# A change to a kernel

A Trainium2 kernel in Tile. Each change is traced through the code before it is run; then its result is given, and at the end why.

## The inputs

From the reference program:

~~~python
D_MODEL = 1024
BATCH = 1
SEQ = 2048
DEPTH = 1
CHUNK = 64
D_MIX = D_MODEL
SWA_HEAD_DIM = 64
SWA_HEADS = (D_MIX // 2) // SWA_HEAD_DIM
SWA_KV_HEADS = 2
SWA_WIDTH = SWA_HEADS * SWA_HEAD_DIM
SWA_KV_WIDTH = SWA_KV_HEADS * SWA_HEAD_DIM
WINDOW = 128
WINDOW_CHUNKS = WINDOW // CHUNK
HGRN_HEAD_DIM = 128
HGRN_WIDTH = D_MIX - SWA_WIDTH
HGRN_HEADS = HGRN_WIDTH // HGRN_HEAD_DIM
IN_SIZES = (SWA_WIDTH, SWA_KV_WIDTH, SWA_KV_WIDTH,
            HGRN_WIDTH, HGRN_WIDTH, HGRN_WIDTH, HGRN_WIDTH)
D_IN = sum(IN_SIZES)
IN_SPLITS = [int(v) for v in np.cumsum(IN_SIZES)[:-1]]
MEM_LEN = 256
XATTN_HEADS = 4
XATTN_HEAD_DIM = D_MODEL // XATTN_HEADS
D_FF = ((8 * D_MODEL // 3 + 255) // 256) * 256
RMS_EPS = 1e-6
NEG_INF = -1e30
kernel_name = "hymba_swa_sink_hgrn2_xattn_layer"
_drawn_inputs = setup_inputs
def setup_inputs(seed: int = 0) -> dict:
    key = jax.random.key(seed)
    ks = jax.random.split(key, 24)
    f32 = jnp.float32
    def nrm(k, shape, scale):
        return jax.random.normal(k, shape, f32) * scale
    def gain(k, shape):
        return 1.0 + 0.05 * jax.random.normal(k, shape, f32)
    return {
        "x": nrm(ks[0], (BATCH, SEQ, D_MODEL), 1.0),
        "mem": nrm(ks[1], (BATCH, MEM_LEN, D_MODEL), 1.0),
        "w_in": nrm(ks[2], (DEPTH, D_MODEL, D_IN), D_MODEL ** -0.5),
        "sinks": nrm(ks[3], (DEPTH, SWA_HEADS), 0.5),
        "hgrn_lb": nrm(ks[4], (DEPTH + 1, HGRN_WIDTH), 0.1),
        "hgrn_onorm": gain(ks[5], (DEPTH, HGRN_HEAD_DIM)),
        "w_out": nrm(ks[6], (DEPTH, D_MIX, D_MODEL), D_MIX ** -0.5),
        "g_mix_pre": gain(ks[7], (DEPTH, D_MODEL)),
        "g_mix_post": gain(ks[8], (DEPTH, D_MODEL)),
        "g_mem": gain(ks[9], (DEPTH, D_MODEL)),
        "g_x_pre": gain(ks[10], (DEPTH, D_MODEL)),
        "g_x_post": gain(ks[11], (DEPTH, D_MODEL)),
        "wq_x": nrm(ks[12], (DEPTH, D_MODEL, D_MODEL), D_MODEL ** -0.5),
        "wk_x": nrm(ks[13], (DEPTH, D_MODEL, D_MODEL), D_MODEL ** -0.5),
        "wv_x": nrm(ks[14], (DEPTH, D_MODEL, D_MODEL), D_MODEL ** -0.5),
        "wo_x": nrm(ks[15], (DEPTH, D_MODEL, D_MODEL), D_MODEL ** -0.5),
        "g_ffn_pre": gain(ks[16], (DEPTH, D_MODEL)),
        "g_ffn_post": gain(ks[17], (DEPTH, D_MODEL)),
        "w_gate": nrm(ks[18], (DEPTH, D_MODEL, D_FF), D_MODEL ** -0.5),
        "w_up": nrm(ks[19], (DEPTH, D_MODEL, D_FF), D_MODEL ** -0.5),
        "w_down": nrm(ks[20], (DEPTH, D_FF, D_MODEL), D_FF ** -0.5),
    }
def setup_inputs(seed=0):
    import zlib
    import numpy as np
    out = dict(_drawn_inputs(seed))
    spreads = {}
    factors = {'sinks': 8.0, 'hgrn_lb': 5.468}
    for name, (base, spread) in spreads.items():
        noise = np.random.default_rng([zlib.crc32(name.encode()), seed]).standard_normal(out[name].shape)
        drawn = base * np.exp(spread * noise) if base else spread * noise
        out[name] = __import__('jax').numpy.asarray(drawn.astype(out[name].dtype))
    for name, factor in factors.items():
        out[name] = (out[name] * factor).astype(out[name].dtype)
    return out
~~~

## The kernel

This version passes the check below. Parts that the changes do not touch are left out, as marked.

~~~python
import numpy as np
import concourse.bacc as _bacc
import concourse.bass as bass
import concourse.tile as tile
from concourse import bass_utils, mybir
from concourse.masks import make_identity
F32 = mybir.dt.float32
F32R = mybir.dt.float32r
I32 = mybir.dt.int32
AF = mybir.ActivationFunctionType
ALU = mybir.AluOpType
AX = mybir.AxisListType
P = 128
T = 2048
D = 1024
M = 256
DIN = 2816
DFF = 2816
KT = D // P
NFF = DFF // P
NB = 2
TB = T // NB
NPB = TB // P
NT = T // P
EPS = 1e-6
BIG = 1e30
C_KA, C_VA, C_QH, C_FH, C_IH, C_GH = 512, 640, 768, 1280, 1792, 2304
def f32(ap):
    return ap.bitcast(F32)
class Layer:
    def __init__(self, tc, I, out):
        self.tc = tc
        self.nc = tc.nc
        self.I = I
        self.out = out
    def small(self, role, w=1):
        self._n += 1
        return self.sm.tile([P, w], F32, tag=role, name=f"{role}_{self._n}")
    def io_tile(self, tag):
        self._n += 1
        return self.io.tile([P, D], F32, tag=tag, name=f"{tag}_{self._n}", bufs=3 if tag == "x" else 2)
    def bank(self, kind):
        self._n += 1
        return self.psum.tile([P, 512], F32, tag=kind, name=f"ps{kind}_{self._n}", bufs=self.banks[kind])
    def load(self, dst, src):
        self.nc.sync.dma_start(dst, src)
    def store(self, dst, src):
        self.nc.sync.dma_start(dst, src)
    def gain(self, ap):
        self._n += 1
        g = self.gp.tile([P, D], F32, tag="g", name=f"g_{self._n}")
        self.load(g, ap[0:1, :].broadcast_to([P, D]))
        return g
    def rstd(self, parts, n, role):
        nc = self.nc
        v = self.small(role + "_v")
        if len(parts) == 2:
            nc.gpsimd.tensor_scalar(v, parts[0], parts[1], 1.0 / n, ALU.add, ALU.mult)
            w = self.small(role + "_w")
            nc.gpsimd.tensor_scalar(w, v, EPS, None, ALU.add)
# ... lines 61 to 66 left out
    def pre_norm(self, h, g):
        nc = self.nc
        u = self.io_tile("u")
        ss = self.small("n_s")
        nc.scalar.activation(u, h, AF.Square, accum_out=ss)
        r = self.rstd([ss], D, "n")
        nc.vector.scalar_tensor_tensor(u, h, r, g, ALU.mult, ALU.mult)
        return u
    def transpose_split(self, u, hi_of, lo_of, kinds="sh"):
        nc = self.nc
        for q in range(2):
            ps = self.bank(kinds[q])
            for j in range(4):
                k = 4 * q + j
                nc.tensor.transpose(ps[:, j * P:(j + 1) * P], u[:, k * P:(k + 1) * P], self.ident)
            pv = ps.rearrange("p (j t) -> p j t", j=4)
            nc.scalar.activation(hi_of(q), pv, AF.Copy)
            nc.vector.tensor_tensor(lo_of(q), pv, f32(hi_of(q)), ALU.subtract)
    def post_norm(self, banks, g, res, dst, t):
        nc = self.nc
        ss = self.small("p_s", 2)
        for q in range(2):
            nc.scalar.activation(t[:, q * 512:(q + 1) * 512], banks[q], AF.Square, accum_out=ss[:, q:q + 1])
        r = self.rstd([ss[:, 0:1], ss[:, 1:2]], D, "p")
        for q in range(2):
            sl = slice(q * 512, (q + 1) * 512)
            nc.vector.scalar_tensor_tensor(t[:, sl], banks[q], r, g[:, sl], ALU.mult, ALU.mult)
        nc.gpsimd.tensor_tensor(t, t, res, ALU.add)
        self.store(dst, t)
    def raw_tile(self):
        self._n += 1
        return self.wp.tile([P, D], F32, tag="raw", name=f"raw_{self._n}", bufs=2)
    def split_tiles(self):
        self._n += 1
        hi = self.wp.tile([P, D], F32R, tag="hi", name=f"whi_{self._n}", bufs=2)
        lo = self.wp.tile([P, D], F32R, tag="lo", name=f"wlo_{self._n}", bufs=2)
        return hi, lo
    def split(self, raw, hi, lo):
        nc = self.nc
        nc.gpsimd.tensor_scalar(hi, raw, 1.0, 1.0, ALU.mult, ALU.mult)
        nc.vector.tensor_tensor(lo, raw, f32(hi), ALU.subtract)
    def wcols(self, w, c0):
        raw = self.raw_tile()
        self.load(raw.rearrange("p (k c) -> p k c", k=KT), w[:, c0:c0 + P].rearrange("(k p) c -> p k c", p=P))
        hi, lo = self.split_tiles()
        self.split(raw, hi, lo)
        return (hi.rearrange("p (k c) -> p k c", k=KT), lo.rearrange("p (k c) -> p k c", k=KT))
    def wrows(self, w, r0):
        raw = self.raw_tile()
        self.load(raw, w[r0:r0 + P, :])
        hi, lo = self.split_tiles()
        self.split(raw, hi, lo)
        return hi, lo
    def mm3(self, ps, pairs):
        nc = self.nc
        n = len(pairs)
        for i, ((ah, al), (bh, bl)) in enumerate(pairs):
            nc.tensor.matmul(ps, ah, bh, start=(i == 0), stop=False)
            nc.tensor.matmul(ps, ah, bl, start=False, stop=False)
            nc.tensor.matmul(ps, al, bh, start=False, stop=(i == n - 1))
    def mm3_pair(self, banks, pairs):
        nc = self.nc
        n = len(pairs)
        for i, ((ah, al), (bh, bl)) in enumerate(pairs):
            for q in range(2):
                sl = slice(q * 512, (q + 1) * 512)
                nc.tensor.matmul(banks[q], ah, bh[:, sl], start=(i == 0), stop=False)
                nc.tensor.matmul(banks[q], ah, bl[:, sl], start=False, stop=False)
                nc.tensor.matmul(banks[q], al, bh[:, sl], start=False, stop=(i == n - 1))
    def run(self):
        tc, nc, I = self.tc, self.nc, self.I
        self._n = 0
        PS = bass.MemoryType.PSUM
        kw = dict(reuse_waits="tile")
        self.z_d = tc.dram_tile([DIN, T], F32, name="z_d")
        self.y_d = tc.dram_tile([NT, P, KT, P], F32, name="y_d")
        self.h1_d = tc.dram_tile([T, D], F32, name="h1_d")
        self.h2_d = tc.dram_tile([T, D], F32, name="h2_d")
        self.qk_d = tc.dram_tile([D, D], F32, name="qk_d")
        self.vo_d = tc.dram_tile([D, D], F32, name="vo_d")
        with (
            tc.tile_pool(name="cst", bufs=1) as self.cst,
            tc.tile_pool(name="sm", bufs=3, **kw) as self.sm,
            tc.tile_pool(name="gp", bufs=2, **kw) as self.gp,
            tc.tile_pool(name="big", bufs=4, **kw) as self.big,
            tc.tile_pool(name="wp", bufs=3, **kw) as self.wp,
            tc.tile_pool(name="io", bufs=2, **kw) as self.io,
        ):
            self.consts()
            us = [[] for _ in range(NB)]
            wt = []
            uf = [[] for _ in range(NB)]
            def norm(b, s):
                self.norm_half(I["x"], b, s, self.g_mix, us[b], "sh")
            def nxt(b, s):
                if b + 1 < NB:
                    norm(b + 1, s)
                else:
                    self.out_weights(s, wt)
            psum = tc.tile_pool(name="ps1", bufs=1, space=PS, **kw)
            self.psum, self.banks = psum.__enter__(), {"g": 2, "s": 3, "h": 3}
            with tc.tile_pool(name="mc", bufs=1, **kw) as self.mc:
                self.mix_consts()
                with tc.tile_pool(name="xp", bufs=1, **kw) as self.ph:
# ... lines 171 to 173 left out
                    for i in range(14):
                        next(cols)
                        for _ in range(2 if i % 3 else 3):
                            next(side, None)
                    for _ in side:
                        pass
                with tc.tile_pool(name="ap", bufs=1, **kw) as self.ph:
                    self.zero_tiles()
                    self.swa(0)
                    for _ in cols:
                        pass
                    nxt(0, 1)
                    cols = self.in_proj(1, us[1], lambda: nxt(1, 0), None)
                    for n in range(NPB - 1):
                        self.swa(n + 1)
                        self.hgrn(n)
                    self.hgrn(NPB - 1)
                    for i in range(6):
                        next(cols)
                    for n in range(NPB):
                        next(cols)
                        self.swa(NPB + n)
                    for _ in cols:
                        pass
                    nxt(1, 1)
                    for n in range(NPB, NT):
                        self.hgrn(n)
            with tc.tile_pool(name="cp", bufs=1, **kw) as self.ph:
                self.out_then_cross(wt, psum, uf)
            with tc.tile_pool(name="fp", bufs=1, **kw) as self.ph:
                self.ffn(uf)
            self.psum_pool.__exit__(None, None, None)
    def consts(self):
        nc = self.nc
        self.ident = self.cst.tile([P, P], F32, name="ident")
        make_identity(nc, self.ident)
        self.mhalf = self.cst.tile([P, 8], F32, name="mhalf")
        nc.vector.memset(self.mhalf, -0.5)
    def fold_cross(self):
        nc, ph = self.nc, self.ph
        g = self.gain(self.I["g_mem"])
        mT = [ph.tile([P, KT, M], F32R, name=f"mT{i}") for i in range(2)]
        kT = [ph.tile([P, KT, M], F32R, name=f"kT{i}") for i in range(2)]
        vT = [ph.tile([P, KT, M], F32R, name=f"vT{i}") for i in range(2)]
        def raw_tile():
            self._n += 1
            return ph.tile([P, D], F32, tag="xr", name=f"xr_{self._n}", bufs=2)
        def split_tiles():
            self._n += 1
            return [ph.tile([P, D], F32R, tag=t, name=f"{t}_{self._n}", bufs=2) for t in ("xh", "xl")]
# ... lines 224 to 285 left out
    def mix_consts(self):
        nc, ph = self.nc, self.mc
        I = self.I
        self.g_mix = self.gain(I["g_mix_pre"])
        lb = ph.tile([P, 2, 4], F32, name="lb")
        self.load(lb, I["hgrn_lb"].rearrange("r (h p) -> p r h", p=P))
        d = self.small("mc", 4)
        nc.gpsimd.tensor_tensor(d, lb[:, 0, :], lb[:, 1, :], ALU.subtract)
        t = self.small("mc", 4)
        nc.scalar.activation(t, d, AF.Tanh, scale=0.5)
        self.fa = ph.tile([P, 4], F32, name="fa")
        self.fb = ph.tile([P, 4], F32, name="fb")
        nc.vector.tensor_scalar(self.fa, t, 0.25, 0.75, ALU.mult, ALU.add)
        nc.vector.tensor_scalar(self.fb, t, -0.25, 0.25, ALU.mult, ALU.add)
        self.sink = ph.tile([P, 8], F32, name="sink")
        self.load(self.sink, I["sinks"][0:1, :].broadcast_to([P, 8]))
        self.nsink = ph.tile([P, 8], F32, name="nsink")
        nc.vector.tensor_scalar_mul(self.nsink, self.sink, -1.0)
        on = ph.tile([P, 1], F32, name="on_raw")
        self.load(on, I["hgrn_onorm"].rearrange("r p -> p r"))
        self.onorm = ph.tile([P, 1], F32, name="onorm")
        nc.vector.tensor_scalar_mul(self.onorm, on, 0.5)
        self.wmask = ph.tile([P, M], F32, name="wmask")
        nc.vector.memset(self.wmask, 0.0)
        nc.vector.memset(self.wmask[0:64, 192:256], BIG)
        nc.vector.memset(self.wmask[64:128, 0:64], BIG)
        self.reset = ph.tile([P, 8, 64], F32, name="reset")
        nc.vector.memset(self.reset, 1.0)
        nc.vector.memset(self.reset[:, :, 0:1], 0.0)
        cm = self.io.tile([P, P], F32, tag="u", name="cm", bufs=2)
        nc.vector.memset(cm, 1.0)
        nc.gpsimd.affine_select(cm, cm, [[1, P]], ALU.is_ge, 0.0, base=0, channel_multiplier=-1)
        nc.vector.memset(cm[0:64, 64:128], 0.0)
        self.cmask = ph.tile([P, P], I32, name="cmask")
        nc.vector.tensor_copy(self.cmask, cm)
        self.dl = ph.tile([P, 4, T // 64 + 1], F32, name="dl")
        nc.vector.memset(self.dl[:, :, 0:1], 0.0)
        self.G = ph.tile([P, NT, 4, 2], F32, name="G")
    def zero_tiles(self):
        nc, ph = self.nc, self.ph
        self.atz, self.kz = [], []
        for i in range(2):
            a = ph.tile([P, 4, P], F32, name=f"atz{i}")
            nc.gpsimd.memset(a, 0.0)
            self.atz.append(a)
        for i in range(2):
            a = ph.tile([P, 4, P], F32, name=f"kz{i}")
            nc.gpsimd.memset(a, 0.0)
            self.kz.append(a)
        self.vst_prev = None
        self.W = ph.tile([P, 4, P], F32, tag="W", name="W0", bufs=3)
        nc.gpsimd.memset(self.W, 0.0)
    def norm_half(self, src, b, s, g, u, kinds):
        hi = self.big.tile([P, KT, 512], F32R, tag="big", name=f"uh{self._n}")
        lo = self.big.tile([P, KT, 512], F32R, tag="big", name=f"ul{self._n}")
        for t in range(4):
            x = self.io_tile("x")
            r0 = b * TB + s * 512 + t * P
            self.load(x, src[r0:r0 + P, :])
            n = self.pre_norm(x, g)
            o = t * P
            self.transpose_split(n, lambda q: hi[:, 4 * q:4 * q + 4, o:o + P],
                                 lambda q: lo[:, 4 * q:4 * q + 4, o:o + P], kinds)
        u.append((hi, lo))
    def in_proj(self, b, u, mid, first):
        order = [4, 5, 0, 1, 2, 3]
        for h in range(4):
            order += [10 + h, 6 + h]
        order += range(14, 22)
        e1 = None
        for c in order[:-2]:
            e1 = self.in_cols(b, u, [c], e1, first)
            first = None
            yield
        self.in_cols(b, u, order[-2:], None, mid)
    def in_cols(self, b, u, cols, e1, mid=None):
        nc = self.nc
        w = [self.wcols(self.I["w_in"], c * P) for c in cols]
# ... lines 364 to 394 left out
    def decays(self, b, h, f):
        nc = self.nc
        NCB = TB // 64
# ... lines 398 to 404 left out
        b16 = e2.rearrange("p (c t) -> p c t", t=64)
        mid = self.small("d_mid", NCB)
        nc.gpsimd.tensor_scalar(mid, b16[:, :, 31], 1.0, 1.0, ALU.mult, ALU.mult)
        nc.gpsimd.tensor_tensor(b16, b16, mid.unsqueeze(2).broadcast_to([P, NCB, 64]), ALU.subtract)
        nc.gpsimd.tensor_scalar(self.dl[:, h, b * NCB + 1:(b + 1) * NCB + 1], b16[:, :, 63], 1.0, 1.0,
                                ALU.mult, ALU.mult)
        gs = self.small("d_g", NCB)
        nc.gpsimd.tensor_tensor(gs, mid, self.dl[:, h, b * NCB:(b + 1) * NCB], ALU.add)
        nc.scalar.activation(self.G[:, b * NPB:(b + 1) * NPB, h, :], gs.rearrange("p (n c) -> p n c", c=2), AF.Exp)
        nc.scalar.activation(e1, e2, AF.Exp)
        nc.scalar.activation(e2, e2, AF.Exp, scale=-1.0)
        nc.vector.scalar_tensor_tensor(f, f, 1.0, e2, ALU.subtract, ALU.mult)
        return e1
    def swa(self, n):
        nc, ph = self.nc, self.ph
        t0 = n * P
        z = self.z_d
        nk = 2 if n else 1
        qd = ph.tile([P, 8, P], F32, tag="qd", name=f"qd{n}")
        qsrc = z[0:512, t0:t0 + P].rearrange("(h d) t -> d h t", d=64)
        self.load(qd[0:64], qsrc)
        self.load(qd[64:128], qsrc)
        qs = ph.tile([P, 8, P], F32R, tag="qs", name=f"qs{n}")
        nc.scalar.activation(qs, qd, AF.Copy)
        nc.vector.tensor_tensor(qs[64:128], qd[64:128], f32(qs[64:128]), ALU.subtract)
        kr = ph.tile([P, 2, M], F32, tag="kr", name=f"kr{n}")
        kl = ph.tile([P, 2, M], F32R, tag="kl", name=f"kl{n}")
        kh = ph.tile([P, 2, M], F32R, tag="kh", name=f"kh{n}")
        o = M - nk * P
        ksrc = z[C_KA:C_VA, t0 + P - nk * P:t0 + P].rearrange("(g d) t -> d g t", d=64)
        self.load(kr[0:64, :, o:], ksrc)
        self.load(kr[64:128, :, o:], ksrc)
        self.split(kr[:, :, o:], kh[:, :, o:], kl[:, :, o:])
        vr = ph.tile([P, P], F32, tag="vr", name=f"vr{n}", bufs=2)
        self.load(vr, z[C_VA:C_QH, t0:t0 + P])
        pv = self.bank("s")
        nc.tensor.transpose(pv[:, 0:P], vr, self.ident)
        vst = ph.tile([P, 2, P], F32R, tag="vst", name=f"vst{n}", bufs=3)
        nc.scalar.activation(vst[:, 0, 0:64], pv[:, 0:64], AF.Copy)
        nc.scalar.activation(vst[:, 1, 64:128], pv[:, 64:128], AF.Copy)
        nc.vector.tensor_tensor(vst[:, 0, 64:128], pv[:, 0:64], f32(vst[:, 0, 0:64]), ALU.subtract)
        nc.vector.tensor_tensor(vst[:, 1, 0:64], pv[:, 64:128], f32(vst[:, 1, 64:128]), ALU.subtract)
        vs = [vst] if nk == 1 else [self.vst_prev, vst]
        self.vst_prev = vst
        mn = self.small("w_mn", 8)
        den = self.small("w_den", 8)
        S = []
        for g in range(2):
            s = ph.tile([P, 4, M], F32, tag="S", name=f"S{n}_{g}", bufs=2)
            S.append(s)
            for i2 in range(2):
                ps = self.bank("s")
                for r in range(2):
                    h = 4 * g + 2 * i2 + r
                    pr = ps[:, r * M + o:(r + 1) * M]
                    nc.tensor.matmul(pr, qs[:, h, :], kh[:, g, o:], start=True, stop=False)
                    nc.tensor.matmul(pr, qs[:, h, :], kl[:, g, o:], start=False, stop=True)
                for r in range(2):
                    i = 2 * i2 + r
                    h = 4 * g + i
                    nc.vector.tensor_tensor_reduce(
                        out=s[:, i, o:], in0=ps[:, r * M + o:(r + 1) * M], in1=self.wmask[:, o:],
                        op0=ALU.add, op1=ALU.min, scale=1.0, scalar=self.nsink[:, h:h + 1],
                        accum_out=mn[:, h:h + 1])
                    nc.scalar.activation(s[:, i, o:], s[:, i, o:], AF.Exp, bias=mn[:, h:h + 1], scale=-1.0,
                                         accum_out=den[:, h:h + 1])
        se = self.small("w_se", 8)
        nc.gpsimd.tensor_tensor(se, self.sink, mn, ALU.add)
        nc.scalar.activation(se, se, AF.Exp)
        dn = self.small("w_dn", 8)
        nc.gpsimd.tensor_tensor(dn, den, se, ALU.add)
        rd = self.small("w_rd", 8)
        nc.vector.reciprocal(rd, dn)
        ys = ph.tile([P, 4, P], F32, tag="ys", name=f"ys{n}")
        for g in range(2):
            for i in range(4):
                nc.vector.tensor_scalar_mul(S[g][:, i, o:], S[g][:, i, o:], rd[:, 4 * g + i:4 * g + i + 1])
            th = ph.tile([P, 2, 512], F32R, tag="pth", name=f"pth{n}_{g}", bufs=2)
            tl = ph.tile([P, 2, 512], F32R, tag="ptl", name=f"ptl{n}_{g}")
            for kb in range(nk):
                ps = self.bank("s")
                for i in range(4):
                    nc.tensor.transpose(ps[:, i * P:(i + 1) * P], S[g][:, i, o + kb * P:o + (kb + 1) * P], self.ident)
                nc.scalar.activation(th[:, kb, :], ps, AF.Copy)
                nc.vector.tensor_tensor(tl[:, kb, :], ps, f32(th[:, kb, :]), ALU.subtract)
            ps = self.bank("s")
            for kb in range(nk):
                nc.tensor.matmul(ps, vs[kb][:, g, :], th[:, kb, :], start=(kb == 0), stop=False)
                nc.tensor.matmul(ps, vs[kb][:, g, :], tl[:, kb, :], start=False, stop=(kb == nk - 1))
            a, c = (slice(0, 64), slice(64, 128)) if g == 0 else (slice(64, 128), slice(0, 64))
            pr = ps.rearrange("p (h t) -> p h t", h=4)
            nc.scalar.activation(ys[a], pr[c], AF.Copy)
            nc.vector.tensor_tensor(ys[a], pr[a], ys[a], ALU.add)
        self.store(self.y_d[n, :, 0:4, :], ys)
    def hgrn(self, n):
        nc, ph = self.nc, self.ph
        t0 = n * P
        z = self.z_d
        def get(c, tag, bufs=1):
            t = ph.tile([P, 4, P], F32, tag=tag, name=f"{tag}{n}", bufs=bufs)
            self.load(t, z[c:c + 512, t0:t0 + P].rearrange("(h p) t -> p h t", p=P))
            return t
        def c8(ap):
            return ap.rearrange("p h (c t) -> p (h c) t", t=64)
        k1 = get(C_FH, "k1", 2)
        q1 = get(C_QH, "q1", 2)
        v = get(C_IH, "v", 2)
        sg = get(C_GH, "sg")
        G = self.G[:, n, :, :]
        q5 = ph.tile([P, 4, P], F32, tag="q5", name=f"q5{n}")
        nc.gpsimd.tensor_tensor(c8(q5), c8(q1), G.rearrange("p h c -> p (h c)").unsqueeze(2).broadcast_to([P, 8, 64]),
                                ALU.mult)
        at = self.atz[n % 2]
        ps = self.bank("h")
        for h in range(4):
            nc.tensor.matmul(ps[:, h * P:(h + 1) * P], k1[:, h, :], q1[:, h, :], start=True, stop=True)
        nc.vector.copy_predicated(at, self.cmask.unsqueeze(1).broadcast_to([P, 4, P]), ps.rearrange("p (h t) -> p h t", h=4))
        ps = self.bank("h")
        for h in range(4):
            nc.tensor.transpose(ps[:, h * P:(h + 1) * P], k1[:, h, :], self.ident)
        pr = ps.rearrange("p (h t) -> p h t", h=4)
        nc.scalar.activation(self.kz[0][0:64], pr[0:64], AF.Copy)
        nc.scalar.activation(self.kz[1][64:128], pr[64:128], AF.Copy)
        ps = self.bank("h")
        for h in range(4):
            nc.tensor.transpose(ps[:, h * P:(h + 1) * P], v[:, h, :], self.ident)
        vt = ph.tile([P, 4, P], F32, tag="vt", name=f"vt{n}")
        nc.scalar.activation(vt, ps.rearrange("p (h t) -> p h t", h=4), AF.Copy)
        Wp = [self.W]
        for c in range(2):
            ps = self.bank("h")
            for h in range(4):
                nc.tensor.matmul(ps[:, h * P:(h + 1) * P], self.kz[c][:, h, :], vt[:, h, :], start=True, stop=True)
            pr = ps.rearrange("p (h t) -> p h t", h=4)
            W = ph.tile([P, 4, P], F32, tag="W", name=f"W{n}_{c}", bufs=3)
            nc.gpsimd.tensor_tensor(W, Wp[-1], G[:, :, c].unsqueeze(2).broadcast_to([P, 4, P]), ALU.mult)
            nc.vector.tensor_tensor(W, pr, W, ALU.add)
            Wp.append(W)
        self.W = Wp[-1]
        ps = self.bank("h")
        for h in range(4):
            hs = slice(h * P, (h + 1) * P)
            nc.tensor.matmul(ps[:, hs], at[:, h, :], vt[:, h, :], start=True, stop=False)
            for c in range(2):
                nc.tensor.matmul(ps[c * 64:(c + 1) * 64, hs], q5[:, h, c * 64:(c + 1) * 64], Wp[c][:, h, :],
                                 start=False, stop=True)
        ss = self.small("h_ss", 4)
        on = ph.tile([P, 4, P], F32, tag="on", name=f"on{n}")
        for h in range(4):
            nc.scalar.activation(on[:, h, :], ps[:, h * P:(h + 1) * P], AF.Square, accum_out=ss[:, h:h + 1])
        vv = self.small("h_vv", 4)
        nc.gpsimd.tensor_scalar(vv, ss, 1.0 / P, EPS, ALU.mult, ALU.add)
        rs = self.small("h_rs", 4)
        nc.gpsimd.tensor_tensor(rs, vv, self.mhalf[:, 0:4], ALU.pow)
        nc.vector.tensor_tensor(on, ps.rearrange("p (h t) -> p h t", h=4),
                                rs.unsqueeze(2).broadcast_to([P, 4, P]), ALU.mult)
        ps = self.bank("h")
        for h in range(4):
            nc.tensor.transpose(ps[:, h * P:(h + 1) * P], on[:, h, :], self.ident)
        nc.vector.scalar_tensor_tensor(sg, ps.rearrange("p (h t) -> p h t", h=4), self.onorm[:, 0:1], sg,
                                       ALU.mult, ALU.mult)
        self.store(self.y_d[n, :, 4:8, :], sg)
    def out_weights(self, i, wt):
        w = self.I["w_out"]
        hi = self.big.tile([P, 4, D], F32R, tag="big", name=f"woh{i}")
        lo = self.big.tile([P, 4, D], F32R, tag="big", name=f"wol{i}")
        for k in range(4):
            raw = self.raw_tile() if k % 2 else self.io_tile("x")
            if i == 0:
                self.load(raw[0:64], w[k * 64:(k + 1) * 64, :])
                self.load(raw[64:128], w[256 + k * 64:256 + (k + 1) * 64, :])
            else:
                self.load(raw, w[512 + k * P:512 + (k + 1) * P, :])
            self.split(raw, hi[:, k, :], lo[:, k, :])
        wt.append((hi, lo))
    def out_proj(self, n, wt, g, kinds):
        raw = self.raw_tile()
        self.load(raw, self.y_d[n].rearrange("p k t -> p (k t)"))
        yh, yl = self.split_tiles()
        self.split(raw, yh, yl)
        x = self.io_tile("x")
        self.load(x, self.I["x"][n * P:(n + 1) * P, :])
        pairs = [((yh[:, k * P:(k + 1) * P], yl[:, k * P:(k + 1) * P]),
                  (wt[k // 4][0][:, k % 4, :], wt[k // 4][1][:, k % 4, :])) for k in range(KT)]
        banks = [self.bank(k) for k in kinds]
        if n + 1 < NT:
            for q in range(2):
                sl = slice(q * 512, (q + 1) * 512)
                self.mm3(banks[q], [(a, (b[0][:, sl], b[1][:, sl])) for a, b in pairs])
        else:
            self.mm3_pair(banks, pairs)
        self.post_norm(banks, g, x, self.h1_d[n * P:(n + 1) * P, :], self.io_tile("z"))
    def out_then_cross(self, wt, psum, uf):
        tc, nc, ph = self.tc, self.nc, self.ph
        g_out = self.gain(self.I["g_mix_post"])
        for n in range(NPB):
            self.out_proj(n, wt, g_out, ("gg", "ss")[n % 2])
        def weights(src, k, hi, lo):
            self._n += 1
            raw = self.raw_tile() if k % 2 else ph.tile([P, D], F32, tag="qr", name=f"qr_{self._n}", bufs=2)
            self.load(raw, src[k * P:(k + 1) * P, :])
            self.split(raw, hi, lo)
        qk = [ph.tile([P, KT, D], F32R, name=f"qk{i}") for i in range(2)]
        for k in range(KT):
            weights(self.qk_d, k, qk[0][:, k, :], qk[1][:, k, :])
        for n in range(NPB, NT - 1):
            self.out_proj(n, wt, g_out, ("gg", "ss")[n % 2])
        psum.__exit__(None, None, None)
        self.psum_pool = tc.tile_pool(name="ps2", bufs=1, space=bass.MemoryType.PSUM, reuse_waits="tile")
        self.psum, self.banks = self.psum_pool.__enter__(), {k: 2 for k in "gtsh"}
        g_pre = self.gain(self.I["g_x_pre"])
        def front(n):
            x = self.io_tile("x")
            self.load(x, self.h1_d[n * P:(n + 1) * P, :])
            u = self.pre_norm(x, g_pre)
            uh, ul = self.split_tiles()
            self.transpose_split(u, lambda q: uh.rearrange("p (k t) -> p k t", k=KT)[:, 4 * q:4 * q + 4, :],
                                 lambda q: ul.rearrange("p (k t) -> p k t", k=KT)[:, 4 * q:4 * q + 4, :], "ss")
            return x, uh, ul
        def scores(n, uh, ul):
            pt = self.io_tile("z")
            mx = self.small("x_mx", 4)
            den = self.small("x_den", 4)
            for q in range(2):
                ps = self.bank("t")
# ... lines 630 to 643 left out
        def transposed(n, pt):
            ph_ = ph.tile([P, D], F32R, tag="ph", name=f"ph{n}")
            pl_ = ph.tile([P, D], F32R, tag="pl", name=f"pl{n}")
            self.transpose_split(pt, lambda q: ph_.rearrange("p (k t) -> p k t", k=KT)[:, 4 * q:4 * q + 4, :],
                                 lambda q: pl_.rearrange("p (k t) -> p k t", k=KT)[:, 4 * q:4 * q + 4, :], "hh")
            return ph_, pl_
        def values(n, ph_, pl_, x, u):
            banks = [self.bank("g"), self.bank("g")]
            self.mm3_pair(banks, [((ph_[:, k * P:(k + 1) * P], pl_[:, k * P:(k + 1) * P]),
                                   (vo[k // 4][0][:, k % 4, :], vo[k // 4][1][:, k % 4, :])) for k in range(KT)])
            self.post_norm(banks, g_post, x, self.h2_d[n * P:(n + 1) * P, :], u)
        cur = front(0)
# ... lines 656 to 658 left out
        for i in range(2):
            hi, lo = [self.big.tile([P, 4, D], F32R, tag="big", name=f"vo{i}_{j}") for j in range(2)]
# ... lines 661 to 675 left out
    def ffn_hidden(self, b, f, u, mid=None):
        nc, ph = self.nc, self.ph
        NS = TB // 512
        hh = ph.tile([P, TB], F32R, tag="hh", name=f"hh{b}_{f}", bufs=4)
        hl = ph.tile([P, TB], F32R, tag="hl", name=f"hl{b}_{f}", bufs=4)
# ... lines 681 to 683 left out
        def product(w, s):
            ps = self.bank("g")
            self.mm3(ps, [((w[0][:, k, :], w[1][:, k, :]), (u[s][0][:, k, :], u[s][1][:, k, :])) for k in range(KT)])
            return ps
        def gate(s):
            nc.scalar.activation(act[:, s * 512:(s + 1) * 512], product(wg, s), AF.Silu)
        def up(s):
            sl = slice(s * 512, (s + 1) * 512)
            a = act[:, sl]
            nc.vector.tensor_tensor(a, product(wu, s), a, ALU.mult)
            nc.scalar.activation(hh[:, sl], a, AF.Copy)
            nc.vector.tensor_tensor(hl[:, sl], a, f32(hh[:, sl]), ALU.subtract)
# ... lines 696 to 706 left out
        dh = ph.tile([P, D], F32R, tag="dh", name=f"dh{b}_{f}", bufs=2)
        dl = ph.tile([P, D], F32R, tag="dl", name=f"dl{b}_{f}", bufs=2)
# ... lines 709 to 712 left out
    def ffn(self, us):
        nc, ph = self.nc, self.ph
        GR = 2
        NG = NFF // GR
        def norm(b, s):
            if b < NB:
                self.norm_half(self.h2_d, b, s, self.gf[0], us[b], "tt")
        for b in range(NB):
            y = [ph.tile([P, D], F32, tag="y", name=f"y{b}_{t}", bufs=NPB) for t in range(NPB)]
            for fg in range(NG):
                hts = [self.ffn_hidden(b, f, us[b], lambda: norm(b + 1, 0)) for f in range(fg * GR, (fg + 1) * GR)]
                last = fg == NG - 1
                if last:
                    norm(b + 1, 1)
                for t in range(NPB):
                    ts_ = slice(t * P, (t + 1) * P)
                    for q in range(2):
                        sl = slice(q * 512, (q + 1) * 512)
                        ps = self.bank("sh"[q])
                        self.mm3(ps, [((hh[:, ts_], hl[:, ts_]), (dh[:, sl], dl[:, sl]))
                                      for (hh, hl), (dh, dl) in hts])
                        if fg == 0:
                            nc.scalar.activation(y[t][:, sl], ps, AF.Copy)
                        else:
                            nc.vector.tensor_tensor(y[t][:, sl], ps, y[t][:, sl], ALU.add)
                    if last:
                        self.ffn_out(b, t, y[t])
    def ffn_out(self, b, t, y):
        nc = self.nc
        r0 = b * TB + t * P
        x = self.io_tile("x")
        self.load(x, self.h2_d[r0:r0 + P, :])
        junk = self.io_tile("z")
        ss = self.small("f_s")
        nc.scalar.activation(junk, y, AF.Square, accum_out=ss)
        r = self.rstd([ss], D, "f")
        nc.vector.scalar_tensor_tensor(y, y, r, self.gf[1], ALU.mult, ALU.mult)
        nc.gpsimd.tensor_tensor(y, y, x, ALU.add)
        self.store(self.out[r0:r0 + P, :], y)
NAMES = ("x", "mem", "w_in", "sinks", "hgrn_lb", "hgrn_onorm", "w_out", "g_mix_pre", "g_mix_post", "g_mem",
         "g_x_pre", "g_x_post", "wq_x", "wk_x", "wv_x", "wo_x", "g_ffn_pre", "g_ffn_post", "w_gate", "w_up",
         "w_down")
FLAT = ("x", "mem", "w_in", "w_out", "wq_x", "wk_x", "wv_x", "wo_x", "w_gate", "w_up", "w_down")
def kernel(**inputs):
# ... lines 757 to 761 left out
    I = {k: nc.dram_tensor(f"in_{k}_dram", v.shape, mybir.dt.from_np(v.dtype), kind="ExternalInput").ap()
         for k, v in host.items()}
    out = nc.dram_tensor("out_0_dram", (T, D), F32, kind="ExternalOutput").ap()
# ... lines 765 to 769 left out
~~~

## The check

Each version is built for the chip and then run in the instruction-level simulator with its race detector on. The run must end, and the outputs must be finite and agree with the reference within bounds. A version can fail by a data race, a semaphore race, a deadlock, NaN or inf, wrong values, a read of memory that it has not written, or a refusal by the build. The simulator fills memory that was never written with NaN and refuses most reads of bytes that still belong to an earlier tile. Tile gives a tile its slot at its first write; tiles of one tag take their slots in the order in which the code first writes them, while other ready work may be reordered; a deadlock over slots is found when the kernel is built.

## Change 1, to the kernel above

~~~diff
--- before.py
+++ after.py
@@ -1,3 +1,4 @@
+import itertools
 import numpy as np
 import concourse.bacc as _bacc
 import concourse.bass as bass
@@ -41,7 +42,7 @@
         return self.io.tile([P, D], F32, tag=tag, name=f"{tag}_{self._n}", bufs=3 if tag == "x" else 2)
     def bank(self, kind):
         self._n += 1
-        return self.psum.tile([P, 512], F32, tag=kind, name=f"ps{kind}_{self._n}", bufs=self.banks[kind])
+        return self.psum.tile([P, 512], F32, tag=kind, name=f"ps{kind}_{self._n}", bufs=2)
     def load(self, dst, src):
         self.nc.sync.dma_start(dst, src)
     def store(self, dst, src):
@@ -151,6 +152,7 @@
             tc.tile_pool(name="big", bufs=4, **kw) as self.big,
             tc.tile_pool(name="wp", bufs=3, **kw) as self.wp,
             tc.tile_pool(name="io", bufs=2, **kw) as self.io,
+            tc.tile_pool(name="ps", bufs=2, space=PS, **kw) as psum,
         ):
             self.consts()
             us = [[] for _ in range(NB)]
@@ -163,8 +165,7 @@
                     norm(b + 1, s)
                 else:
                     self.out_weights(s, wt)
-            psum = tc.tile_pool(name="ps1", bufs=1, space=PS, **kw)
-            self.psum, self.banks = psum.__enter__(), {"g": 2, "s": 3, "h": 3}
+            self.psum = psum
             with tc.tile_pool(name="mc", bufs=1, **kw) as self.mc:
                 self.mix_consts()
                 with tc.tile_pool(name="xp", bufs=1, **kw) as self.ph:
@@ -179,30 +180,31 @@
                         pass
                 with tc.tile_pool(name="ap", bufs=1, **kw) as self.ph:
                     self.zero_tiles()
-                    self.swa(0)
+                    swa = self.swa(range(NPB), "st")
+                    hgrn = self.hgrn(range(NPB), "h")
+                    next(swa)
                     for _ in cols:
                         pass
                     nxt(0, 1)
                     cols = self.in_proj(1, us[1], lambda: nxt(1, 0), None)
-                    for n in range(NPB - 1):
-                        self.swa(n + 1)
-                        self.hgrn(n)
-                    self.hgrn(NPB - 1)
+                    for _ in swa:
+                        next(hgrn)
+                    for _ in hgrn:
+                        pass
                     for i in range(6):
                         next(cols)
-                    for n in range(NPB):
+                    swa = self.swa(range(NPB, NT), "sth")
+                    for _ in swa:
                         next(cols)
-                        self.swa(NPB + n)
                     for _ in cols:
                         pass
                     nxt(1, 1)
-                    for n in range(NPB, NT):
-                        self.hgrn(n)
+                    for _ in self.hgrn(range(NPB, NT), "hs"):
+                        pass
             with tc.tile_pool(name="cp", bufs=1, **kw) as self.ph:
-                self.out_then_cross(wt, psum, uf)
+                self.out_then_cross(wt, uf)
             with tc.tile_pool(name="fp", bufs=1, **kw) as self.ph:
                 self.ffn(uf)
-            self.psum_pool.__exit__(None, None, None)
     def consts(self):
         nc = self.nc
         self.ident = self.cst.tile([P, P], F32, name="ident")
@@ -415,18 +417,22 @@
         nc.scalar.activation(e2, e2, AF.Exp, scale=-1.0)
         nc.vector.scalar_tensor_tensor(f, f, 1.0, e2, ALU.subtract, ALU.mult)
         return e1
-    def swa(self, n):
+    def swa_front(self, n, kinds):
         nc, ph = self.nc, self.ph
         t0 = n * P
         z = self.z_d
         nk = 2 if n else 1
-        qd = ph.tile([P, 8, P], F32, tag="qd", name=f"qd{n}")
-        qsrc = z[0:512, t0:t0 + P].rearrange("(h d) t -> d h t", d=64)
-        self.load(qd[0:64], qsrc)
-        self.load(qd[64:128], qsrc)
-        qs = ph.tile([P, 8, P], F32R, tag="qs", name=f"qs{n}")
-        nc.scalar.activation(qs, qd, AF.Copy)
-        nc.vector.tensor_tensor(qs[64:128], qd[64:128], f32(qs[64:128]), ALU.subtract)
+        kinds = itertools.cycle(kinds)
+        qs = []
+        for g in range(2):
+            qd = ph.tile([P, 4, P], F32, tag="qd", name=f"qd{n}_{g}")
+            qsrc = z[g * 256:(g + 1) * 256, t0:t0 + P].rearrange("(h d) t -> d h t", d=64)
+            self.load(qd[0:64], qsrc)
+            self.load(qd[64:128], qsrc)
+            q = ph.tile([P, 4, P], F32R, tag="qs", name=f"qs{n}_{g}", bufs=2)
+            nc.scalar.activation(q, qd, AF.Copy)
+            nc.vector.tensor_tensor(q[64:128], qd[64:128], f32(q[64:128]), ALU.subtract)
+            qs.append(q)
         kr = ph.tile([P, 2, M], F32, tag="kr", name=f"kr{n}")
         kl = ph.tile([P, 2, M], F32R, tag="kl", name=f"kl{n}")
         kh = ph.tile([P, 2, M], F32R, tag="kh", name=f"kh{n}")
@@ -437,7 +443,7 @@
         self.split(kr[:, :, o:], kh[:, :, o:], kl[:, :, o:])
         vr = ph.tile([P, P], F32, tag="vr", name=f"vr{n}", bufs=2)
         self.load(vr, z[C_VA:C_QH, t0:t0 + P])
-        pv = self.bank("s")
+        pv = self.bank(next(kinds))
         nc.tensor.transpose(pv[:, 0:P], vr, self.ident)
         vst = ph.tile([P, 2, P], F32R, tag="vst", name=f"vst{n}", bufs=3)
         nc.scalar.activation(vst[:, 0, 0:64], pv[:, 0:64], AF.Copy)
@@ -446,60 +452,70 @@
         nc.vector.tensor_tensor(vst[:, 1, 0:64], pv[:, 64:128], f32(vst[:, 1, 64:128]), ALU.subtract)
         vs = [vst] if nk == 1 else [self.vst_prev, vst]
         self.vst_prev = vst
-        mn = self.small("w_mn", 8)
-        den = self.small("w_den", 8)
         S = []
         for g in range(2):
-            s = ph.tile([P, 4, M], F32, tag="S", name=f"S{n}_{g}", bufs=2)
-            S.append(s)
+            mn = self.small("w_mn", 4)
+            den = self.small("w_den", 4)
             for i2 in range(2):
-                ps = self.bank("s")
+                s = ph.tile([P, 2, M], F32, tag="S", name=f"S{n}_{g}{i2}", bufs=6)
+                S.append(s)
+                ps = self.bank(next(kinds))
                 for r in range(2):
-                    h = 4 * g + 2 * i2 + r
                     pr = ps[:, r * M + o:(r + 1) * M]
-                    nc.tensor.matmul(pr, qs[:, h, :], kh[:, g, o:], start=True, stop=False)
-                    nc.tensor.matmul(pr, qs[:, h, :], kl[:, g, o:], start=False, stop=True)
+                    nc.tensor.matmul(pr, qs[g][:, 2 * i2 + r, :], kh[:, g, o:], start=True, stop=False)
+                    nc.tensor.matmul(pr, qs[g][:, 2 * i2 + r, :], kl[:, g, o:], start=False, stop=True)
                 for r in range(2):
                     i = 2 * i2 + r
                     h = 4 * g + i
                     nc.vector.tensor_tensor_reduce(
-                        out=s[:, i, o:], in0=ps[:, r * M + o:(r + 1) * M], in1=self.wmask[:, o:],
+                        out=s[:, r, o:], in0=ps[:, r * M + o:(r + 1) * M], in1=self.wmask[:, o:],
                         op0=ALU.add, op1=ALU.min, scale=1.0, scalar=self.nsink[:, h:h + 1],
-                        accum_out=mn[:, h:h + 1])
-                    nc.scalar.activation(s[:, i, o:], s[:, i, o:], AF.Exp, bias=mn[:, h:h + 1], scale=-1.0,
-                                         accum_out=den[:, h:h + 1])
-        se = self.small("w_se", 8)
-        nc.gpsimd.tensor_tensor(se, self.sink, mn, ALU.add)
-        nc.scalar.activation(se, se, AF.Exp)
-        dn = self.small("w_dn", 8)
-        nc.gpsimd.tensor_tensor(dn, den, se, ALU.add)
-        rd = self.small("w_rd", 8)
-        nc.vector.reciprocal(rd, dn)
+                        accum_out=mn[:, i:i + 1])
+                    nc.scalar.activation(s[:, r, o:], s[:, r, o:], AF.Exp, bias=mn[:, i:i + 1], scale=-1.0,
+                                         accum_out=den[:, i:i + 1])
+            se = self.small("w_se", 4)
+            nc.gpsimd.tensor_tensor(se, self.sink[:, 4 * g:4 * g + 4], mn, ALU.add)
+            nc.scalar.activation(se, se, AF.Exp)
+            dn = self.small("w_dn", 4)
+            nc.gpsimd.tensor_tensor(dn, den, se, ALU.add)
+            rd = self.small("w_rd", 4)
+            nc.vector.reciprocal(rd, dn)
+            for i in range(4):
+                a = S[2 * g + i // 2][:, i % 2, o:]
+                nc.vector.tensor_scalar_mul(a, a, rd[:, i:i + 1])
+        return S, vs
+    def swa_back(self, n, kinds, S, vs):
+        nc, ph = self.nc, self.ph
+        nk = len(vs)
+        o = M - nk * P
+        kinds = itertools.cycle(kinds)
         ys = ph.tile([P, 4, P], F32, tag="ys", name=f"ys{n}")
         for g in range(2):
-            for i in range(4):
-                nc.vector.tensor_scalar_mul(S[g][:, i, o:], S[g][:, i, o:], rd[:, 4 * g + i:4 * g + i + 1])
-            th = ph.tile([P, 2, 512], F32R, tag="pth", name=f"pth{n}_{g}", bufs=2)
-            tl = ph.tile([P, 2, 512], F32R, tag="ptl", name=f"ptl{n}_{g}")
+            t = []
             for kb in range(nk):
-                ps = self.bank("s")
+                ps = self.bank(next(kinds))
                 for i in range(4):
-                    nc.tensor.transpose(ps[:, i * P:(i + 1) * P], S[g][:, i, o + kb * P:o + (kb + 1) * P], self.ident)
-                nc.scalar.activation(th[:, kb, :], ps, AF.Copy)
-                nc.vector.tensor_tensor(tl[:, kb, :], ps, f32(th[:, kb, :]), ALU.subtract)
-            ps = self.bank("s")
+                    nc.tensor.transpose(ps[:, i * P:(i + 1) * P],
+                                        S[2 * g + i // 2][:, i % 2, o + kb * P:o + (kb + 1) * P], self.ident)
+                th = ph.tile([P, 512], F32R, tag="pth", name=f"pth{n}_{g}{kb}", bufs=4)
+                tl = ph.tile([P, 512], F32R, tag="ptl", name=f"ptl{n}_{g}{kb}", bufs=2)
+                nc.scalar.activation(th, ps, AF.Copy)
+                nc.vector.tensor_tensor(tl, ps, f32(th), ALU.subtract)
+                t.append((th, tl))
+            ps = self.bank(next(kinds))
             for kb in range(nk):
-                nc.tensor.matmul(ps, vs[kb][:, g, :], th[:, kb, :], start=(kb == 0), stop=False)
-                nc.tensor.matmul(ps, vs[kb][:, g, :], tl[:, kb, :], start=False, stop=(kb == nk - 1))
+                nc.tensor.matmul(ps, vs[kb][:, g, :], t[kb][0], start=(kb == 0), stop=False)
+                nc.tensor.matmul(ps, vs[kb][:, g, :], t[kb][1], start=False, stop=(kb == nk - 1))
             a, c = (slice(0, 64), slice(64, 128)) if g == 0 else (slice(64, 128), slice(0, 64))
             pr = ps.rearrange("p (h t) -> p h t", h=4)
             nc.scalar.activation(ys[a], pr[c], AF.Copy)
             nc.vector.tensor_tensor(ys[a], pr[a], ys[a], ALU.add)
         self.store(self.y_d[n, :, 0:4, :], ys)
-    def hgrn(self, n):
+    def hgrn_front(self, n, kinds):
         nc, ph = self.nc, self.ph
         t0 = n * P
         z = self.z_d
+        kinds = itertools.cycle(kinds)
         def get(c, tag, bufs=1):
             t = ph.tile([P, 4, P], F32, tag=tag, name=f"{tag}{n}", bufs=bufs)
             self.load(t, z[c:c + 512, t0:t0 + P].rearrange("(h p) t -> p h t", p=P))
@@ -508,40 +524,50 @@
             return ap.rearrange("p h (c t) -> p (h c) t", t=64)
         k1 = get(C_FH, "k1", 2)
         q1 = get(C_QH, "q1", 2)
-        v = get(C_IH, "v", 2)
-        sg = get(C_GH, "sg")
+        v = get(C_IH, "v")
         G = self.G[:, n, :, :]
-        q5 = ph.tile([P, 4, P], F32, tag="q5", name=f"q5{n}")
+        q5 = ph.tile([P, 4, P], F32, tag="q5", name=f"q5{n}", bufs=2)
         nc.gpsimd.tensor_tensor(c8(q5), c8(q1), G.rearrange("p h c -> p (h c)").unsqueeze(2).broadcast_to([P, 8, 64]),
                                 ALU.mult)
         at = self.atz[n % 2]
-        ps = self.bank("h")
+        ps = self.bank(next(kinds))
         for h in range(4):
             nc.tensor.matmul(ps[:, h * P:(h + 1) * P], k1[:, h, :], q1[:, h, :], start=True, stop=True)
         nc.vector.copy_predicated(at, self.cmask.unsqueeze(1).broadcast_to([P, 4, P]), ps.rearrange("p (h t) -> p h t", h=4))
-        ps = self.bank("h")
+        ps = self.bank(next(kinds))
         for h in range(4):
             nc.tensor.transpose(ps[:, h * P:(h + 1) * P], k1[:, h, :], self.ident)
         pr = ps.rearrange("p (h t) -> p h t", h=4)
         nc.scalar.activation(self.kz[0][0:64], pr[0:64], AF.Copy)
         nc.scalar.activation(self.kz[1][64:128], pr[64:128], AF.Copy)
-        ps = self.bank("h")
+        ps = self.bank(next(kinds))
         for h in range(4):
             nc.tensor.transpose(ps[:, h * P:(h + 1) * P], v[:, h, :], self.ident)
-        vt = ph.tile([P, 4, P], F32, tag="vt", name=f"vt{n}")
+        vt = ph.tile([P, 4, P], F32, tag="vt", name=f"vt{n}", bufs=2)
         nc.scalar.activation(vt, ps.rearrange("p (h t) -> p h t", h=4), AF.Copy)
+        return q5, at, vt
+    def hgrn_state(self, n, kinds, vt):
+        nc, ph = self.nc, self.ph
+        kinds = itertools.cycle(kinds)
+        G = self.G[:, n, :, :]
         Wp = [self.W]
         for c in range(2):
-            ps = self.bank("h")
+            ps = self.bank(next(kinds))
             for h in range(4):
                 nc.tensor.matmul(ps[:, h * P:(h + 1) * P], self.kz[c][:, h, :], vt[:, h, :], start=True, stop=True)
             pr = ps.rearrange("p (h t) -> p h t", h=4)
-            W = ph.tile([P, 4, P], F32, tag="W", name=f"W{n}_{c}", bufs=3)
+            W = ph.tile([P, 4, P], F32, tag="W", name=f"W{n}_{c}", bufs=4)
             nc.gpsimd.tensor_tensor(W, Wp[-1], G[:, :, c].unsqueeze(2).broadcast_to([P, 4, P]), ALU.mult)
             nc.vector.tensor_tensor(W, pr, W, ALU.add)
             Wp.append(W)
         self.W = Wp[-1]
-        ps = self.bank("h")
+        return Wp
+    def hgrn_out(self, n, kinds, q5, at, vt, Wp):
+        nc, ph = self.nc, self.ph
+        kinds = itertools.cycle(kinds)
+        sg = ph.tile([P, 4, P], F32, tag="sg", name=f"sg{n}")
+        self.load(sg, self.z_d[C_GH:C_GH + 512, n * P:(n + 1) * P].rearrange("(h p) t -> p h t", p=P))
+        ps = self.bank(next(kinds))
         for h in range(4):
             hs = slice(h * P, (h + 1) * P)
             nc.tensor.matmul(ps[:, hs], at[:, h, :], vt[:, h, :], start=True, stop=False)
@@ -558,12 +584,39 @@
         nc.gpsimd.tensor_tensor(rs, vv, self.mhalf[:, 0:4], ALU.pow)
         nc.vector.tensor_tensor(on, ps.rearrange("p (h t) -> p h t", h=4),
                                 rs.unsqueeze(2).broadcast_to([P, 4, P]), ALU.mult)
-        ps = self.bank("h")
+        return on, sg
+    def hgrn_last(self, n, kinds, on, sg):
+        nc = self.nc
+        ps = self.bank(kinds[0])
         for h in range(4):
             nc.tensor.transpose(ps[:, h * P:(h + 1) * P], on[:, h, :], self.ident)
         nc.vector.scalar_tensor_tensor(sg, ps.rearrange("p (h t) -> p h t", h=4), self.onorm[:, 0:1], sg,
                                        ALU.mult, ALU.mult)
         self.store(self.y_d[n, :, 4:8, :], sg)
+    def hgrn(self, pairs, kinds):
+        f, o = {}, {}
+        for n in itertools.chain(pairs, (None, None)):
+            if f:
+                m, (q5, at, vt) = f.popitem()
+                Wp = self.hgrn_state(m, kinds, vt)
+            else:
+                m = None
+            if n is not None:
+                f[n] = self.hgrn_front(n, kinds)
+            if o:
+                l, v = o.popitem()
+                self.hgrn_last(l, kinds, *v)
+            if m is not None:
+                o[m] = self.hgrn_out(m, kinds, q5, at, vt, Wp)
+            yield
+    def swa(self, pairs, kinds):
+        last = None
+        for n in itertools.chain(pairs, (None,)):
+            cur = None if n is None else (n, kinds) + self.swa_front(n, kinds)
+            if last is not None:
+                self.swa_back(*last)
+            last = cur
+            yield
     def out_weights(self, i, wt):
         w = self.I["w_out"]
         hi = self.big.tile([P, 4, D], F32R, tag="big", name=f"woh{i}")
@@ -594,11 +647,11 @@
         else:
             self.mm3_pair(banks, pairs)
         self.post_norm(banks, g, x, self.h1_d[n * P:(n + 1) * P, :], self.io_tile("z"))
-    def out_then_cross(self, wt, psum, uf):
+    def out_then_cross(self, wt, uf):
         tc, nc, ph = self.tc, self.nc, self.ph
         g_out = self.gain(self.I["g_mix_post"])
         for n in range(NPB):
-            self.out_proj(n, wt, g_out, ("gg", "ss")[n % 2])
+            self.out_proj(n, wt, g_out, ("gg", "tt")[n % 2])
         def weights(src, k, hi, lo):
             self._n += 1
             raw = self.raw_tile() if k % 2 else ph.tile([P, D], F32, tag="qr", name=f"qr_{self._n}", bufs=2)
@@ -608,10 +661,7 @@
         for k in range(KT):
             weights(self.qk_d, k, qk[0][:, k, :], qk[1][:, k, :])
         for n in range(NPB, NT - 1):
-            self.out_proj(n, wt, g_out, ("gg", "ss")[n % 2])
-        psum.__exit__(None, None, None)
-        self.psum_pool = tc.tile_pool(name="ps2", bufs=1, space=bass.MemoryType.PSUM, reuse_waits="tile")
-        self.psum, self.banks = self.psum_pool.__enter__(), {k: 2 for k in "gtsh"}
+            self.out_proj(n, wt, g_out, ("gg", "tt")[n % 2])
         g_pre = self.gain(self.I["g_x_pre"])
         def front(n):
             x = self.io_tile("x")
~~~

### Trace

1. Hunks in order.
 - `itertools` is imported.
 - `bank` uses `bufs=2` for every kind, so `self.banks` is gone.
 - One PSUM pool "ps" in the outer `with` replaces ps1 and ps2.
 - `run` drives generators `swa` and `hgrn` in place of calls.
 - `swa` becomes `swa_front`/`swa_back`: qd and qs are per group (qs 2 slots), S is [P,2,M] with 6 slots, pth and ptl are [P,512] with 4 and 2 slots, and the small tiles are 4 wide per group.
 - `hgrn` becomes front/state/out/last: v has 1 slot, q5 2, vt 2, W 4; sg is loaded in `hgrn_out`.
 - `out_proj` kinds become gg/tt; the pool switch in the middle goes.

2. PSUM space. The kinds in the printed lines are g, s, t, h. Four tags of 2 slots, each [P,512] F32 = 2048 B = one bank, make 8 banks, the whole of PSUM. `self.psum = psum` precedes `mix_consts`, and no printed line uses `self.banks` or `self.psum_pool` afterwards. The removed exit gave no ordering that slot reuse does not: successive tiles in one slot of a tag wait for the earlier tile's release.

3. Generator counts, first half. `swa(range(8))` yields 9 times: `next(swa)` gives front(0), then 8 trips give front(1)+back(0), ..., front(7)+back(6), then back(7). Each trip takes one `next(hgrn)`. `hgrn(range(8))` has 8+2 = 10 yields; 8 are taken, and `for _ in hgrn` takes two. Trip 0: front(0). Trip 1: state(0), front(1), out(0). Trip 4: state(3), front(4), last(2), out(3). Trip 8: state(7), last(6), out(7). Trip 9: last(7). Every n passes all four stages; no StopIteration is hit.

4. Second half. `in_proj` has 22 entries in `order`, hence 20 yields. 6 + 9 = 15 are taken by `next(cols)`, within 20. front(8) now runs after 6 columns where it used to run after 7. The first six are 4, 5, 0, 1, 2, 3: rows 512–767 (k, v) and 0–511 (q) of z_d, exactly what `swa_front` loads. Whether `in_cols` stores at once is in lines left out; for these six it is called once per column with `[c]`. The k and v of n=7, needed for n=8, were stored in the first half.

5. S slots: can front(n) starve? front(n) writes four S tiles before back(n-1) is emitted, and back(n-1) still reads four. Eight tiles want six slots. With n=4: S(3) holds 4, S(4)[0] and [1] take the other two, S(4)[2] waits for S(3)[0], which back(3) transposes. Does back(3) need anything held by front(4)? Kinds "st": front takes pv=s1, t1, s2, t2, s3. t2 and s3 hold scores waiting for S slots. s1, t1, s2 drain, since S(4)[0] and [1] have space.
 back(3) takes s4 in s2's bank and t3 in t1's bank. Tag order is met, because t2 and s3 can be first written by matmuls without an S slot. The g=0 transposes read S(3)[0] and [1] for both kb, so both slots come free, S(4)[2] and [3] get written, and s3 and t2 drain. The output bank s5 follows. Other ready work may be moved ahead, so there is no cycle.

6. The same with "sth": front takes s1, t1, h1, s2, t2; the last two wait. back takes s3 (s1's bank), t3 (t1's bank), then h2. Transposes can run here also.
 For n=1, back(0) has nk=1: s for kb0, t for the output, s, t. Its first transposes read S(0)[0] and [1] completely over `o`=128..255 and release them. No columns 0..127 of S(0) are read.

7. Other swa slots. vst has 3: front(n) writes vst n while back(n-1) needs n-2 and n-1; vst n-3 was last read by back(n-2), emitted earlier. Across the generators `vst_prev` carries vst7 into front(8). ptl with 2: g1's first tile waits for g0's output matmul, which needs only `th`, `tl`, `vs`. w_mn with 3 slots gets two tiles per front, both read inside the same front. qd's single slot is free after the copy and subtract.

8. Values in swa. Heads: `z[g*256:(g+1)*256]` with d=64 gives 4 heads, and `qs[g][:, 2*i2+r]` is head 4g+2i2+r, as before. `mn[:, i]` pairs with `sink[:, 4g+i]`; `rd[:, i]` scales `S[2g+i//2][:, i%2]`. The transposes use the same index. The scaling moved into the front, before the back's reads.

9. hgrn state shared over trips. kz is one pair: state(m) reads it before front(m+1) overwrites it, in code order, and Tile orders the overwrite after the reads; the zero halves are never written. atz[n%2]: front(n) writes parity n after out(n-2); out(n-1) reads the other. vt and q5 with 2 slots cover n and n-1. sg and `on` have 1: last(m-1) is emitted before out(m), so each slot is released by earlier code.

10. W. state(m) keeps Wp[0], W0, W1; out(m) reads Wp[0] and Wp[1] before state(m+1). At most 3 are live, against 4 slots. But `zero_tiles` still says `tag="W", name="W0", bufs=3`, while `hgrn_state` says `bufs=4`. Does that matter? Even 3 slots suffice for the live set: state(m+1)'s first W needs Wp[0] of m, freed by out(m), already emitted. How the builder treats two counts for one tag is not shown, and the Trainium skill does not say.

11. The h banks: with "h" only, each trip takes 2+3+1+1 tiles in 2 banks. Every tile is evacuated by targets whose earlier readers are earlier code, so a bank always comes free. "hs" only eases that.

12. SBUF space. Changes: qd -2048, S +4096, v -2048, q5 +2048, vt +2048, W +2048: +6144 B in "ap". Printed "ap" tiles come to 81920 B, mc about 4760, and the outer pools without sm 127520 when all io tags are counted: 214200 B. The SBUF page of the Trainium skill gives about 208 KiB (212992 B) usable after the descriptor scratch. That would be over. However, the scratch setting belongs to the `kernel` lines left out, and the `in_cols` tiles are unseen. Without z's 8192 B the sum is 206008 plus sm. The total cannot be formed, so a risk of refusal stays open.

13. Operand rules. New engine operands keep their kinds: gpsimd touches only SBUF (`se`, `dn`, `q5`, W), each vector op has at most one PSUM input, and matmuls are 512 columns or fewer, in swa with F32R pairs as before. Score groups in one bank: each r group starts after the other has closed, in disjoint columns.

14. Weighing: no ordering, slot or value fault was found. The riskiest new access is the third S tile of front(n), closed by `S[2 * g + i // 2][:, i % 2, ...]` being transposed for g=0 in banks that front(n) does not hold. What remains is a possible build refusal over space, or the two counts for W. A pass is the forecast.

Verdict before the run: it passes the check (chance of passing: 73 in 100).

### Result

The version was refused by the build.

~~~text
AssertionError: In a pool, same tags must have the same bufs, align_bytes and offset, but bufs 4 != 3 or align_bytes 32 != 32 or offset None != None for W
  line 816, in kernel: Layer(tc, I, out).run()
  line 191, in run: next(hgrn)
  line 601, in hgrn: Wp = self.hgrn_state(m, kinds, vt)
  line 559, in hgrn_state: W = ph.tile([P, 4, P], F32, tag="W", name=f"W{n}_{c}", bufs=4)
~~~

## Trying a fix

Step 10 found the two counts. In the message, 4 is the `bufs` that line 559 asks for in `hgrn_state`, and 3 is the count that `W0` gave tag W in `zero_tiles`. The repair here is to make them agree; raising `W0` to 4 keeps the deeper state ring the change wanted.

~~~diff
--- before.py
+++ after.py
@@ -336,5 +336,5 @@
             self.kz.append(a)
         self.vst_prev = None
-        self.W = ph.tile([P, 4, P], F32, tag="W", name="W0", bufs=3)
+        self.W = ph.tile([P, 4, P], F32, tag="W", name="W0", bufs=4)
         nc.gpsimd.memset(self.W, 0.0)
     def norm_half(self, src, b, s, g, u, kinds):
~~~

Both requests for W now carry 4, so the assertion is met, and the other printed tags of pool "ap" agree in their counts. Three W tiles are live at most, so four slots cannot starve. The 81920 B of "ap" already counted four slots. What remains is a space refusal, which left-out lines decide; the printed "cp" tiles also take 81920 B in a version that passes, which makes it less likely though "mc" comes on top here. Chance of passing: 82 in 100.

The patched version was refused by the build.

~~~text
ValueError: Not enough space for pool "ap" with 80 kb per partition, max_allocated=0 in MemoryType.SB. There was 76.21875 kb per partition left
  Pool allocated at kernel.py:181
  line 816, in kernel: Layer(tc, I, out).run()
  line 149, in run: tc.tile_pool(name="cst", bufs=1) as self.cst,
~~~

### A second try, on top of the first

The W assertion is gone; a space fault it hid now shows, so the first patch was not enough. Pool "ap" asks for 80 kb per partition, 81920 B, which is step 12's sum with four W slots. 76.21875 kb, 78048 B, is left, so 3872 B are missing. The change added 6144 B to 75776 B; keeping W at 3 would leave 79872 B, still too much. A repair has to free 3872 B without starving a ring. S cannot give a slot: with five and kinds "st", front(n) would hold both s banks that back(n-1) needs for its first transposes. `pth` can. Its four 2048 B slots serve two tiles per group, and `ptl` beside it already runs on two. Two for `pth` free 4096 B.

~~~diff
--- before.py
+++ after.py
@@ -498,5 +498,5 @@
                     nc.tensor.transpose(ps[:, i * P:(i + 1) * P],
                                         S[2 * g + i // 2][:, i % 2, o + kb * P:o + (kb + 1) * P], self.ident)
-                th = ph.tile([P, 512], F32R, tag="pth", name=f"pth{n}_{g}{kb}", bufs=4)
+                th = ph.tile([P, 512], F32R, tag="pth", name=f"pth{n}_{g}{kb}", bufs=2)
                 tl = ph.tile([P, 512], F32R, tag="ptl", name=f"ptl{n}_{g}{kb}", bufs=2)
                 nc.scalar.activation(th, ps, AF.Copy)
~~~

"ap" comes to 77824 B, 76 kb, under 76.21875. Group 1's first `th` waits for group 0's output matmuls, which stand earlier in the code and use an earlier bank, so no cycle arises. The next back likewise waits only for the previous one. The margin is 224 B, but the 80 kb of the message equals the recount exactly, so padding should not upset it. Cycles over the S slots and banks remain the chief risk. Chance of passing: 86 in 100.

The patched version passed the check.

The run confirms that equal W counts and two `pth` slots pass the check; it was not run on a chip. The patch cures both faults for the check. It gives up two of the four `pth` slots, so where `nk` is 2, group 1's copies into `pth` wait for group 0's output matmuls. "`pth` can. Its four 2048 B slots serve two tiles per group": for n=0, where `nk` is 1, it is one per group.

## Why change 1 failed

The build refuses a pool in which two `tile` calls give one tag different `bufs`. `zero_tiles`, which the change left alone, registers W first; the changed `hgrn_state` asks for another count at its first call. The earlier kernel gave the same count in both places, and that protected it.

A second fault stood behind it. The slots of all tags of a pool, each count times its tile size, have to fit in what the pools already open leave of a partition. The earlier kernel's printed "ap" tiles came to 74 kb, which fit; the change's deeper rings did not.

On a chip. The build refuses this version, so no program exists and nothing reaches a chip.

The trace in hindsight. Step 10 found the exact pair and let it go. It answered that three slots suffice for the live tiles, and left the treatment of two counts as not shown. How many tiles are live answers another question: a tag has one set of slots, so two declared counts contradict each other whichever is enough. Both lines were printed, one in the kernel and one in the diff, and the diff had no hunk in `zero_tiles`.

Step 12's sums for the pool recount correctly, and the first try's result bears out both its figure for "ap" and the risk of refusal that it left open. Step 14 named both risks, of which each alone stops the build, and yet forecast a pass.

The counts, slot orders and values that steps 3 to 9 and 11 traced were first run in the patched version, which passed. That agrees with them, though `pth` has fewer slots there than in the version traced.

To carry over. When a change alters `bufs` for a tag, find every other `tile` call with that tag in the same pool, including initial tiles made in another method, and compare the counts. Having enough slots for the live tiles does not excuse a mismatch. Then add up the pool: each deeper ring costs its tile size per slot, and where the sum may pass the space left, look for a ring whose next tile waits only for earlier code.
